# A change to a kernel

A Trainium2 kernel in raw Bass. Each change is traced through the code before it is run; then its result is given, and at the end why.

## The inputs

From the reference program:

~~~python
D_MODEL = 2048
BATCH = 1
SEQ = 256
DEPTH = 1
HEAD_DIM = 128
NSA_HEADS = 8
NSA_KV_GROUPS = 2
NSA_HEADS_PER_GROUP = NSA_HEADS // NSA_KV_GROUPS
NSA_WIDTH = NSA_HEADS * HEAD_DIM
NSA_KV = NSA_KV_GROUPS * HEAD_DIM
NSA_BRANCHES = 3
CMP_BLOCK = 32
CMP_STRIDE = 16
CMP_HIDDEN = 512
SEL_BLOCK = 64
N_SELECT = 16
WINDOW = 512
DIFF_HEADS = 4
DIFF_QK_DIM = 128
DIFF_V_DIM = 2 * DIFF_QK_DIM
DIFF_WIDTH = DIFF_HEADS * DIFF_V_DIM
MIX_WIDTH = NSA_WIDTH + DIFF_WIDTH
IN_SIZES = (NSA_WIDTH,
            NSA_KV, NSA_KV,
            NSA_KV, NSA_KV,
            NSA_KV, NSA_KV,
            NSA_HEADS * NSA_BRANCHES,
            NSA_WIDTH,
            2 * DIFF_HEADS * DIFF_QK_DIM,
            2 * DIFF_HEADS * DIFF_QK_DIM,
            DIFF_WIDTH,
            DIFF_WIDTH)
IN_WIDTH = sum(IN_SIZES)
Q_BLOCK = 128
ROPE_THETA = 10000.0
NORM_EPS = 1e-6
SUBLN_EPS = 1e-5
NEG_INF = -1e30
FORCE_SCORE = 1e9
kernel_name = 'hymba_nsa_diffattn_hybrid'
def setup_inputs(seed: int = 0) -> dict:
    key = jax.random.key(seed)
    ks = jax.random.split(key, 16)
    f32 = jnp.float32
    nrm = lambda k, shape, s: jax.random.normal(k, shape, f32) * s
    return {
        'x': nrm(ks[0], (BATCH, SEQ, D_MODEL), 1.0),
        'norm_w': 1.0 + nrm(ks[1], (DEPTH, D_MODEL), 0.01),
        'w_in': nrm(ks[2], (DEPTH, D_MODEL, IN_WIDTH), D_MODEL ** -0.5),
        'cmp_pos': nrm(ks[3], (DEPTH, CMP_BLOCK, HEAD_DIM), 0.1),
        'cmp_k_w1': nrm(ks[4], (DEPTH, CMP_BLOCK * HEAD_DIM, CMP_HIDDEN), (CMP_BLOCK * HEAD_DIM) ** -0.5),
        'cmp_k_w2': nrm(ks[5], (DEPTH, CMP_HIDDEN, HEAD_DIM), CMP_HIDDEN ** -0.5),
        'cmp_v_w1': nrm(ks[6], (DEPTH, CMP_BLOCK * HEAD_DIM, CMP_HIDDEN), (CMP_BLOCK * HEAD_DIM) ** -0.5),
        'cmp_v_w2': nrm(ks[7], (DEPTH, CMP_HIDDEN, HEAD_DIM), CMP_HIDDEN ** -0.5),
        'lam_q1': nrm(ks[8], (DEPTH, DIFF_QK_DIM), 0.1),
        'lam_k1': nrm(ks[9], (DEPTH, DIFF_QK_DIM), 0.1),
        'lam_q2': nrm(ks[10], (DEPTH, DIFF_QK_DIM), 0.1),
        'lam_k2': nrm(ks[11], (DEPTH, DIFF_QK_DIM), 0.1),
        'subln_w': 1.0 + nrm(ks[12], (DEPTH, DIFF_V_DIM), 0.01),
        'w_out': nrm(ks[13], (DEPTH, MIX_WIDTH, D_MODEL), MIX_WIDTH ** -0.5),
        'final_norm_w': 1.0 + nrm(ks[14], (D_MODEL,), 0.01),
    }
def setup_inputs(seed=0):
    import zlib
    import numpy as np
    out = dict(_drawn_inputs(seed))
    spreads = {}
    factors = {'norm_w': 8.0,
     'cmp_pos': 5.129,
     'lam_q1': 2.807,
     'lam_k1': 3.762,
     'lam_q2': 2.878,
     'subln_w': 8.0,
     'final_norm_w': 5.568}
    for name, (base, spread) in spreads.items():
        noise = np.random.default_rng([zlib.crc32(name.encode()), seed]).standard_normal(out[name].shape)
        drawn = base * np.exp(spread * noise) if base else spread * noise
        out[name] = __import__('jax').numpy.asarray(drawn.astype(out[name].dtype))
    for name, factor in factors.items():
        out[name] = (out[name] * factor).astype(out[name].dtype)
    return out
~~~

## The kernel

This version passes the check below. Parts that the changes do not touch are left out, as marked.

~~~python
from contextlib import ExitStack
import numpy as np
import concourse.bass as bass
from concourse import mybir
P = 128
D_MODEL, SEQ, HEAD = 2048, 256, 128
TT = SEQ // P
KT = D_MODEL // P
CH = 4
NB = 512
CMP_BLOCK, CMP_STRIDE, CMP_HIDDEN = 32, 16, 512
N_CMP = (SEQ - CMP_BLOCK) // CMP_STRIDE + 1
NC = 16
SCALE = float(HEAD) ** -0.5
NEG = -1e30
NORM_EPS, SUBLN_EPS = 1e-6, 1e-5
LAMBDA_INIT = 0.8 - 0.6
THETA = 10000.0
COLS = {}
_at = 0
for _n, _w in (("qa", 1024), ("kc", 256), ("vc", 256), ("ks", 256), ("vs", 256), ("kw", 256), ("vw", 256),
               ("gate", 24), ("za", 1024), ("qb", 1024), ("kb", 1024), ("vb", 1024), ("zb", 1024)):
    COLS[_n] = (_at, _w)
    _at += _w
N_GATE = 24
BLOCKS = [("kc", "vc"), ("ks", "kw"), ("vs", "vw"), ("qa", 0), ("qa", 1), ("qb", 0), ("kb", 0), ("qb", 1),
          ("kb", 1), ("vb", 0), ("vb", 1), ("za", 0), ("za", 1), ("zb", 0), ("zb", 1)]
N_IN = len(BLOCKS)
N_OUT = D_MODEL // NB
# ... lines 30 to 37 stand in the diff
LAST = {s[:2]: c for c, s in enumerate(STREAM)}
HALVED = [c for c, s in enumerate(STREAM) if s[0] not in ("ck", "cv")]
PLACE = {c: i for i, c in enumerate(HALVED)}
# ... lines 41 to 68 stand in the diff
C_N = 492
def unit_a(u):
    return u // 2, 1 + u % 2
def program(nc, stream, w_gate, xT, x, norm_w, cmp_pos, ck_w2, cv_w2, lam, subln_w, final_w, consts, out):
    f32, f32r, bf16 = mybir.dt.float32, mybir.dt.float32r, mybir.dt.bfloat16
    ALU, ACT, AX = mybir.AluOpType, mybir.ActivationFunctionType, mybir.AxisListType
    with ExitStack() as ctx:
        base = (nc.sbuf_base + 31) // 32 * 32
        top = [base]
        def region(n):
            top[0] += n
            return top[0] - n
        def sb(name, shape, dt=f32, at=None):
            n = int(np.prod(shape[1:])) * (2 if dt == bf16 else 4)
            return nc.alloc_sbuf_tensor_at(name, shape, dt, offset=region((n + 31) // 32 * 32) if at is None else at)
# ... lines 84 to 90 stand in the diff
        wlo = sb("wlo", [P, SPLIT, CH * NB], f32r)
        r1, r2, r3 = region(32768), region(16384), region(8192)
        r_e, r_p = region(6144), region(6144)
        r_s = region(8192)
        stage = sb("stage", [P, TT, NB], at=r_s)
        stage2 = sb("stage2", [P, TT, NB], at=r_s + 4096)
        sq = sb("sq", [P, D_MODEL], at=r_s)
        const = sb("const", [P, C_N])
        const16 = sb("const16", [P, 2 * P], bf16)
        small = sb("small", [P, 64])
        gate = sb("gate", [P, TT, N_GATE])
        kcmpT = sb("kcmpT", [P, 2 * NC])
        nw = sb("nw", [P, KT])
# ... lines 104 to 110 stand in the diff
        qbT = sb("qbT", [P, 8, SEQ], at=r1)
        kbT = sb("kbT", [P, 8, SEQ], at=r1 + 8192)
        vb = sb("vb_hi", [P, TT, 1024], f32r, at=r1 + 16384)
        ob = sb("ob", [P, TT, 1024], at=r1 + 24576)
        vbd = sb("vbd", [P, 2, P], at=r1 + 24576)
        pcT = sb("pcT", [P, TT, P], at=r1 + 24576 + 4096)
        cs = sb("cs", [P, TT, 8, NC], at=r1 + 24576 + 5120)
        ce = sb("ce", [P, TT, 8, NC], at=r1 + 24576 + 6144)
        fw = sb("fw", [P, D_MODEL], at=r1 + 16384)
        xTs = sb("xTs", [P, KT, SEQ], at=r2)
        warm = sb("warm", [P, P], bf16, at=r2 - 256)
        qaT = sb("qaT", [P, 8, SEQ], at=r2)
        kaT = sb("kaT", [P, 4, SEQ], at=r2 + 8192)
        va = sb("va_hi", [P, TT, NB], f32r, at=r2 + 12288)
        vb_lo = sb("vb_lo", [P, TT, 1024], f32r, at=r2)
        subw = sb("subw", [P, 2 * HEAD], at=r2 + 15360)
# ... lines 127 to 132 stand in the diff
        e0 = sb("e0", [P, 4, P], at=r_e)
        e1 = sb("e1", [P, 4, SEQ], at=r_e + 2048)
        gwf = sb("gwf", [P, KT, N_GATE], at=r_e)
        gw = sb("gw", [P, KT, 32], at=r_e + 4 * KT * N_GATE)
        pT = sb("pT_hi", [P, 3, NB], f32r, at=r_p)
        junk = sb("junk", [P, 2, NB], at=r_p)
        kvcT = sb("kvcT", [P, 4, SEQ], at=r_p)
        zT = [sb("zT0", [P, 4, SEQ], at=r1), sb("zT1", [P, 4, SEQ], at=r1 + 4096)] + [sb("zT2", [P, 4, SEQ], at=r_e)] * 2
        assert top[0] <= nc.sbuf_usable_end, (top[0], nc.sbuf_usable_end)
        cos = const[:, C_COS:C_COS + 128].rearrange("p (t d) -> p t d", t=TT)
        sin = const[:, C_SIN:C_SIN + 128].rearrange("p (t d) -> p t d", t=TT)
        ident = const[:, C_ID:C_ID + 128]
        cadd = const[:, C_CADD:C_CADD + 32].rearrange("p (t n) -> p t n", t=TT)
        c01 = const[:, C_C01:C_C01 + 32].rearrange("p (t n) -> p t n", t=TT)
        sel4 = const[:, C_SEL:C_SEL + 32]
        parity = const[:, C_HM:C_HM + 2]
        half = const[:, C_HALF:C_HALF + 4]
        ident16, mask16 = const16[:, 0:P], const16[:, P:2 * P]
        rstd, nrstd, ssq = small[:, 0:2], small[:, 2:4], small[:, 4:6]
        nmax, sums, coef = small[:, 6:14], small[:, 14:22], small[:, 22:30]
        nlam, lamd = small[:, 30:31], small[:, 32:34]
        ssb, rsb = small[:, 34:38], small[:, 38:42]
        ssy, rsy = small[:, 42:50], small[:, 50:52]
        ssyt, ssyl = small[:, 52:54], small[:, 54:58]
        posT = sb("posT", [P, CMP_BLOCK])
        cstat = sb("cstat", [P, 2, TT * 8])
        assert top[0] <= nc.sbuf_usable_end, (top[0], nc.sbuf_usable_end)
        def bank(name, n=1):
            return ctx.enter_context(nc.psum_tensor(name, [P, n, NB] if n > 1 else [P, NB], f32))
        acc = [bank(f"acc{i}") for i in range(3)]
        S = bank("S", 3)
# ... lines 164 to 170 left out
        raw_in = [sem(f"raw_in{i}") for i in range(RAW)]
        row_in = [sem(f"row_in{i}") for i in range(ROW_RAW)]
# ... lines 173 to 176 left out
        nw_in, warm_ready, x_in, const_in, subw_in, fw_in, w2_in, gw_in, lam_in = (
            sem(n) for n in ("nw_in", "warm_ready", "x_in", "const_in", "subw_in", "fw_in", "w2_in", "gw_in", "lam_in"))
        h_hi, h_lo = sem("h_hi"), sem("h_lo")
        first_hi, first_lo = sem("first_hi"), sem("first_lo")
        x_squared, rstd_steps, tables = sem("x_squared"), sem("rstd_steps"), sem("tables")
# ... lines 182 to 184 left out
        kvc_turned, kvc_taken = sem("kvc_turned"), sem("kvc_taken")
        heads_turned, z_turned = sem("heads_turned"), sem("z_turned")
        mask_ready = sem("mask_ready")
        blk_zero, blk_sum = sem("blk_zero"), sem("blk_sum")
        hid_done, hid_taken, hid_turned, hid_act = (sem(n) for n in ("hid_done", "hid_taken", "hid_turned", "hid_act"))
        cmp_out, kcmp_ready, vbd_ready = sem("cmp_out"), sem("kcmp_ready"), sem("vbd_ready")
        gw_ready, g_done, g_taken, g_turned, g_exp = (
            sem(n) for n in ("gw_ready", "g_done", "g_taken", "g_turned", "g_exp"))
        lam_sums, lam_exp = sem("lam_sums"), sem("lam_exp")
        scores_done, max_ready, exp_done, probs_ready = (
            sem(n) for n in ("scores_done", "max_ready", "exp_done", "probs_ready"))
        probs_turned, pT_hi_ready, pT_lo_ready, pv_done, o_taken = (
            sem(n) for n in ("probs_turned", "pT_hi_ready", "pT_lo_ready", "pv_done", "o_taken"))
        cs_done, cs_masked, cs_shift, ce_done, pc_ready, pc_turned, pcT_ready, pc_taken = (
            sem(n) for n in ("cs_done", "cs_masked", "cs_shift", "ce_done", "pc_ready", "pc_turned", "pcT_ready", "pc_taken"))
        ob_squared, ob_rstd, ob_ready = (sem(n) for n in ("ob_squared", "ob_rstd", "ob_ready"))
        zb_ready, mix_f, mix_hi, mix_lo = (sem(n) for n in ("zb_ready", "mix_f", "mix_hi", "mix_lo"))
        y_squared, yw_ready, y_sum, y_rstd, y_out_s, y_out_v = (
            sem(n) for n in ("y_squared", "yw_ready", "y_sum", "y_rstd", "y_out_s", "y_out_v"))
        y_half, y_last, yw_last, half_done = (sem(n) for n in ("y_half", "y_last", "yw_last", "half_done"))
        stored, vstep, pstep = sem("stored"), sem("vstep"), sem("pstep")
        READERS = {b: "v" for b in range(N_IN + N_OUT)}
        READERS.update({0: "vs", 2: "sv", 9: "sv", 10: "sv", 11: "s", 12: "s", 13: "s", 14: "s"})
        def reads(engine, uses):
            return sum(engine in READERS[n // TT] for n in range(uses))
# ... lines 210 to 215 stand in the diff
        def turned(b):
            return SQ // 2 * ROPE.index(b)
        def ends(c):
            return c in LAST.values()
        def wait_used(eng, c):
            if c in (K_END, V_END):
                eng.wait_ge(hid_done, 1 + (STREAM[c][0] == "cv"))
            elif ends(c):
                eng.wait_ge(acc_done, TT * (block_of(c) + 1))
            else:
                eng.wait_ge(chunk_used, sum(not ends(i) for i in range(c + 1)))
        def firsts(c, k):
            return sum(c2 < c or (c2 == c and k2 <= k) for c2, k2, n in W_PIECES if k2 + n < CH)
        def x_piece(eng, p):
            k, n = X_PIECES[p]
            eng.dma_start(xTs[:, k:k + n, :], xT[:, k:k + n, :]).then_inc(xT_in[p], 16)
        block = ctx.enter_context(nc.Block())
        @block.sync
        def _(sp):
            for i, (c, k, n) in enumerate(W_PIECES):
                if (c, k) in ((0, 0), (2, 0)):
                    x_piece(sp, 0 if c == 0 else 3)
                sp.dma_start(raw[:, c, k * NB:(k + n) * NB], stream[c, :, k * NB:(k + n) * NB]).then_inc(w_in[i], 16)
            x_piece(sp, 4)
            x_piece(sp, 5)
            for c in LOADS:
                if c in ROW_PLACE:
# ... lines 243 to 249 stand in the diff
                sp.wait_ge(lo_ready, n - RAW + 1)
                if c == RELOAD:
                    sp.wait_ge(pv_done, TT * N_UNITS)
                    sp.dma_start(x_nat[:, :, :], x.rearrange("(t p) d -> p t d", p=P)).then_inc(x_in, 16)
                sp.dma_start(raw[:, n % RAW, :], stream[c, :, :]).then_inc(raw_in[n % RAW], 16)
                if RAW < c <= RAW + TT:
                    t = c - RAW - 1
                    sp.dma_start(x_nat[:, t, :], x[t * P:(t + 1) * P, :]).then_inc(x_in, 16)
            for n in (1, 0, 2, 3):
                if n:
                    sp.wait_ge(y_out_v, n)
                else:
                    sp.wait_ge(y_out_s, 1)
                sp.dma_start(out[0:P, n * NB:(n + 1) * NB], x_nat[:, 0, n * NB:(n + 1) * NB]).then_inc(stored, 16)
            sp.wait_ge(y_out_v, N_OUT)
            sp.wait_ge(y_out_s, TT)
            sp.dma_start(out[P:2 * P, 0:2 * NB], x_nat[:, 1, 0:2 * NB]).then_inc(stored, 16)
            sp.wait_ge(stored, 16 * (N_OUT + 2))
        @block.gpsimd
        def _(pool):
            def link(ins):
                link.n += 1
                ins.then_inc(pstep, 1)
                pool.wait_ge(pstep, link.n)
            link.n = 0
# ... lines 275 to 284 left out
            pool.wait_ge(x_squared, TT)
# ... lines 286 to 303 left out
            for b in ROPE:
# ... lines 305 to 326 left out
        def _(act):
# ... lines 328 to 332 left out
            def split_hi(c):
                n = PLACE[c]
                act.wait_ge(raw_in[n % RAW], 16 * (n // RAW))
                wait_used(act, HALVED[n - SPLIT])
                act.activation(whi[:, n % SPLIT, :], raw[:, n % RAW, :], ACT.Copy).then_inc(hi_ready, 1)
            def split_hi_piece(i):
                c, k, n = W_PIECES[i]
                act.wait_ge(w_in[i], 16)
                if c >= SPLIT and k == 0:
                    wait_used(act, c - SPLIT)
                act.activation(whi[:, c % SPLIT, k * NB:(k + n) * NB], raw[:, c, k * NB:(k + n) * NB], ACT.Copy)\
                    .then_inc(hi_ready if k + n == CH else first_hi, 1)
            def h_hi_piece(k):
                act.activation(hT[0][:, k, :], xTs[:, k, :], ACT.Copy, scale=nw[:, k:k + 1]).then_inc(h_hi, 1)
            def x_hi(c, i):
                if c in H_AT:
                    k = CH * H_AT[c] + i
                    for p, (k0, _) in enumerate(X_PIECES):
# ... lines 351 to 353 left out
            def start(c):
                for i in range(CH):
                    x_hi(c, i)
                    for p, (c2, k2, _) in enumerate(W_PIECES):
# ... lines 358 to 376 left out
            def take_hid(k):
                act.wait_ge(hid_done, k + 1)
# ... lines 379 to 457 left out
            act.dma_start(posT[:, :], cmp_pos).then_inc(const_in, 16)
            start(1)
            def take(c, t):
                for b in (2, 9, 10):
                    if c == LAST["in", b]:
                        take_v(b, t)
                for b in range(11, N_IN):
                    if c == LAST["in", b]:
                        silu_z(b, t)
            for c in range(N_CHUNKS):
                take(c - 1, 1)
                for u in range(N_UNITS):
                    if c == UNIT_AT[u] + 4:
                        take_pT(u)
                if c + 2 < 4:
                    start(c + 2)
                elif c in PLACE and PLACE[c] + 2 < len(HALVED):
                    for i in range(CH):
                        x_hi(c + 2, i)
                    split_hi(HALVED[PLACE[c] + 2])
                if c == 4:
                    act.dma_start(gwf[:, :, :], w_gate).then_inc(gw_in, 16)
                if c == HEADS_AT[0] + 1:
                    take_kvc()
# ... lines 482 to 488 stand in the diff
                        if t:
                            act.wait_ge(x_squared, t)
                        act.activation(sq[:, :], x_nat[:, t, :], ACT.Square, accum_out=ssq[:, t:t + 1])\
                            .then_inc(x_squared, 1)
                if c == 6:
                    act.wait_ge(rstd_steps, 2)
                    take_vc()
                if c == GATE_AT + 1:
                    act.wait_ge(g_done, 1)
                    act.activation(gT[:, :], O[:, 1, 0:SEQ], ACT.Copy).then_inc(g_taken, 1)
                if c == GATE_TURN + 1:
                    act.wait_ge(g_turned, 1)
# ... lines 501 to 506 stand in the diff
                    take_hid(0)
                if c == HID_TURN[0] + 1:
                    silu_hid(0)
                if c == KEYS_AT + 1:
                    act.wait_ge(cmp_out, 1)
# ... lines 512 to 523 stand in the diff
                for u in range(N_UNITS):
                    if c == UNIT_AT[u] + 1:
                        exps(u)
                if c == UNIT_AT[1] + 5:
                    take_oa(0)
                if c == UNIT_AT[3] + 5:
                    take_oa(1)
                for u in range(N_A, N_UNITS):
                    if c == UNIT_AT[u] + 5:
                        square_ob(u)
                if c == UNIT_AT[5]:
                    act.wait_ge(pv_done, TT * N_A)
                    act.dma_start(subw[:, :], subln_w.partition_broadcast(P)).then_inc(subw_in, 16)
                if c == UNIT_AT[-1] + 6:
                    act.wait_ge(pv_done, TT * N_UNITS)
                    act.dma_start(fw[:, :], final_w.partition_broadcast(P)).then_inc(fw_in, 16)
                for b in range(11, N_IN):
                    if c == MIX_AT[b]:
                        mix_hi_part(b)
                for n in range(N_OUT - 1):
                    if c == LAST["out", n] + 2:
                        for t in range(TT):
                            square_y(n, t)
                take(c, 0)
            for t in range(TT):
# ... lines 549 to 555 left out
        def _(dve):
# ... lines 557 to 562 left out
            def split_lo(c):
                n = PLACE[c]
                dve.wait_ge(hi_ready, n + 1)
                dve.tensor_tensor(wlo[:, n % SPLIT, :], raw[:, n % RAW, :], whi[:, n % SPLIT, :].bitcast(f32), ALU.subtract)\
                    .then_inc(lo_ready, 1)
            def x_lo(c, i):
                if c in H_AT:
                    k = CH * H_AT[c] + i
# ... lines 571 to 573 left out
            def start(c):
                for i in range(CH):
                    x_lo(c, i)
                    for c2, k2, n in W_PIECES:
                        if (c2, k2) == (c, i):
                            last = k2 + n == CH
# ... lines 580 to 584 left out
                            dve.tensor_tensor(wlo[:, c % SPLIT, at], raw[:, c, at], whi[:, c % SPLIT, at].bitcast(f32),
# ... lines 586 to 589 left out
            def rope(b, t):
                n = ROPE.index(b)
# ... lines 592 to 595 left out
                if n > 1:
                    dve.wait_ge(heads_turned, turned(ROPE[n - 1]))
# ... lines 598 to 617 left out
            def turn_heads(b, rows):
                n = ROPE.index(b)
                if rows[0] == 0:
# ... lines 621 to 623 left out
                    if b == 5:
                        dve.wait_ge(hid_done, 2)
# ... lines 626 to 648 left out
            def take_v_lo(b, t):
# ... lines 650 to 652 left out
                if b == 2:
                    dve.wait_ge(x_squared, TT)
# ... lines 655 to 729 left out
            def take(c, t):
                for b in ROPE[1:]:
                    if c == LAST["in", b]:
                        rope(b, t)
                for b in (2, 9, 10):
                    if c == LAST["in", b]:
                        take_v_lo(b, t)
                for n in range(N_OUT - 1):
                    if c == LAST["out", n]:
# ... lines 739 to 741 left out
            for c in range(N_CHUNKS):
                take(c - 1, 1)
                if c == LAST["in", Z[-1]] + 1:
                    gate_ob(Z[-1])
                    turn_z(Z[-1], range(0, 2))
                if c == VALUES_AT + 1:
# ... lines 748 to 760 left out
                    dve.wait_ge(tables, 2 * TT)
                    for t in range(TT):
                        rope(0, t)
                if c + 2 < 4:
                    start(c + 2)
                elif c in PLACE and PLACE[c] + 2 < len(HALVED):
                    for i in range(CH):
                        x_lo(c + 2, i)
                    split_lo(HALVED[PLACE[c] + 2])
                if c + 2 == RELOAD:
                    dve.wait_ge(x_in, 16 * TT + 16)
                if c == LAST["in", Z[-1]] + 2:
                    turn_z(Z[-1], range(2, 4))
                for k, w in enumerate(("ck", "cv")):
                    if c == (8, 13)[k]:
                        dve.wait_ge(kvc_taken, TT)
                        dve.wait_ge(blk_zero, 2)
                        src = bass.AP(kvcT, kvcT[:, 2 * k:2 * k + 2, :].offset,
                                      [list(kvcT[:, :, :].ap[0]), [1, CMP_BLOCK], [SEQ, 2], [CMP_STRIDE, N_CMP]])
                        dve.tensor_tensor(blkf[w][:, :, :, 0:N_CMP], src,
                                          posT[:, :].unsqueeze(2).unsqueeze(3).to_broadcast([P, CMP_BLOCK, 2, N_CMP]),
                                          ALU.add).then_inc(blk_sum, 1)
                if c == 7:
                    dve.wait_ge(gw_in, 16)
                    dve.wait_ge(blk_zero, 3)
# ... lines 786 to 792 stand in the diff
                    dve.tensor_reduce(lamd, lamp[:, :, :], AX.X, ALU.add).then_inc(lam_sums, 1)
                if c == GATE_TURN + 2:
# ... lines 795 to 800 stand in the diff
                    cst = cs[:, :, :, :].rearrange("p t h n -> p (t h) n")
                    dve.wait_ge(cs_done, TT)
                    for t in range(TT):
                        dve.tensor_tensor(cs[:, t, :, :], S[:, 0, t * P:(t + 1) * P].rearrange("p (h n) -> p h n", h=8),
                                          cadd[:, t:t + 1, :].to_broadcast([P, 8, NC]), ALU.add).then_inc(cs_masked, 1)
                    dve.wait_ge(cs_masked, TT)
# ... lines 807 to 813 stand in the diff
                    link(dve.reciprocal(cstat[:, 1, :], cstat[:, 0, :]))
                    c3 = cstat[:, 1, :].rearrange("p (t h) -> p t h", t=TT)
                    g0 = gate[:, :, :].rearrange("p t (h b) -> p t h b", b=3)[:, :, :, 0]
                    link(dve.tensor_tensor(c3, c3, g0, ALU.mult))
                    for t in range(TT):
                        last = dve.tensor_tensor(ce[:, t, :, :], ce[:, t, :, :], c01[:, t:t + 1, :].to_broadcast([P, 8, NC]),
                                                 ALU.mult)
                    link(last)
                    dve.tensor_tensor(cet, cet, cstat[:, 1, :].unsqueeze(2).to_broadcast([P, TT * 8, NC]), ALU.mult)\
                        .then_inc(pc_ready, 1)
                for u in range(N_UNITS):
                    if c == UNIT_AT[u] + 1:
                        maxes(u)
                    if c == UNIT_AT[u] + 2:
                        (weights if u < N_A else weights_b)(u)
                for u in range(N_A, N_UNITS):
                    if c == UNIT_AT[u] + 5:
                        take_ob(u)
                for b in ROPE[1:]:
                    if c == HEADS_AT[b]:
                        turn_heads(b, range(0, 2))
                    if c == HEADS_AT[b] + 1:
                        turn_heads(b, range(2, 4))
                for b in Z:
                    if c == Z_AT[b] and b < Z[-1]:
# ... lines 839 to 880 left out
        def _(pe):
            shared = {"units": 0, "pT": 0}
            def products(c, tiles=(0, 1)):
                kind, _, j = STREAM[c]
# ... lines 885 to 887 left out
                s = PLACE[c] % SPLIT
                if c in H_AT:
                    pe.wait_ge(h_hi, CH * (j + 1))
                    pe.wait_ge(h_lo, CH * (j + 1))
# ... lines 892 to 896 left out
                for t in tiles:
# ... lines 898 to 901 left out
                    for i in range(CH):
                        k = CH * j + i
# ... lines 904 to 915 left out
            def last_products(c, t):
                n, s = TT * block_of(c) + t, PLACE[c] % SPLIT
                banks_free()
                for h, (to, first, done) in enumerate(((acc_bank(n)[:, 0:NB // 2], False, half_done),
                                                       (S[:, 0, 0:NB // 2], True, acc_done))):
                    at = slice(h * NB // 2, (h + 1) * NB // 2)
                    for i in range(CH):
                        k = CH * STREAM[c][2] + i
                        xh, xl = (m[:, k % 8, t * P:(t + 1) * P] for m in mixT[k // 8])
                        wh, wl = (w[:, s, i * NB:(i + 1) * NB][:, at] for w in (whi, wlo))
                        pe.matmul(to, xh, wh, start=first and i == 0, stop=False)
                        pe.matmul(to, xh, wl, start=False, stop=False)
                        last = pe.matmul(to, xl, wh, start=False, stop=k == KT - 1)
                    last.then_inc(done, 1)
            def first_products(c):
                _, b, j = STREAM[c]
                for i in range(CH):
                    k = CH * j + i
                    piece = [(c2, k2, n) for c2, k2, n in W_PIECES if (c2, k2) == (c, i)]
                    wh, wl = (w[:, c % SPLIT, i * NB:(i + 1) * NB] for w in (whi, wlo))
                    xh, xl = ([h[:, k, t * P:(t + 1) * P] for t in range(TT)] for h in hT)
                    pe.wait_ge(h_hi, k + 1)
                    for _, k2, n in piece:
                        pe.wait_ge(hi_ready if k2 + n == CH else first_hi, c + 1 if k2 + n == CH else firsts(c, k2))
                    for t in range(TT):
                        pe.matmul(acc_bank(TT * b + t), xh[t], wh, start=k == 0, stop=False)
                    pe.wait_ge(h_lo, k + 1)
                    for t in range(TT):
                        pe.matmul(acc_bank(TT * b + t), xl[t], wh, start=False, stop=False)
                    for _, k2, n in piece:
                        pe.wait_ge(lo_ready if k2 + n == CH else first_lo, c + 1 if k2 + n == CH else firsts(c, k2))
                    for t in range(TT):
                        last = pe.matmul(acc_bank(TT * b + t), xh[t], wl, start=False, stop=False)
                last.then_inc(chunk_used, 1)
            def products_cmp(c):
# ... lines 951 to 963 stand in the diff
                if shared["units"]:
                    pe.wait_ge(exp_done, 8 * shared["units"])
                if shared["pT"]:
                    pe.wait_ge(pT_lo_ready, 3 * shared["pT"])
            def turn_kvc():
                pe.wait_ge(const_in, 32)
                for t in range(TT):
                    pe.wait_ge(rope_ready, t + 1)
                    pe.wait_ge(acc_read["s"], t + 1)
                    for h in range(4):
                        last = pe.transpose(S[:, 1 + t, h * P:(h + 1) * P], stage[:, t, h * P:(h + 1) * P], ident)
                    last.then_inc(kvc_turned, 1)
            def gate_products():
                pe.wait_ge(gw_ready, 1)
                for k in range(KT):
                    i = k % 4
                    last = pe.matmul(O[32 * i:32 * (i + 1), 1, 0:SEQ], gw[:, k, :], xTs[:, k, :], start=k < 4,
                                     stop=k >= KT - 4, tile_position=(0, 32 * i))
                last.then_inc(g_done, 1)
            def turn_gates():
                pe.wait_ge(g_taken, 1)
                pe.wait_ge(kvc_taken, TT)
                banks_free()
                for t in range(TT):
# ... lines 988 to 1016 left out
            def cmp_scores(t):
                if t == 0:
                    banks_free()
                    pe.wait_ge(kcmp_ready, 1)
                    pe.wait_ge(heads_turned, turned(4))
                for h in range(8):
                    for i in range(4):
                        last = pe.matmul(S[32 * i:32 * (i + 1), 0, (8 * t + h) * NC:(8 * t + h + 1) * NC],
                                         qaT[:, h, t * P + 32 * i:t * P + 32 * (i + 1)],
                                         kcmpT[:, (h // 4) * NC:(h // 4 + 1) * NC], start=True, stop=True,
                                         tile_position=(0, 32 * i))
                last.then_inc(cs_done, 1)
            def turn_cmp():
                banks_free()
                pe.wait_ge(pc_ready, 1)
                for t in range(TT):
                    last = pe.transpose(S[:, 0, t * P:(t + 1) * P], ce[:, t, :, :].rearrange("p h n -> p (h n)"), ident)
                last.then_inc(pc_turned, 1)
            def scores(u):
                if u < N_A:
                    g, br = unit_a(u)
                    maps = [(qaT[:, 4 * g + i, :], kaT[:, 2 * (br - 1) + g, :]) for i in range(4)]
                else:
                    maps = [(qbT[:, 4 * m + 2 * (u - N_A) + h, :], kbT[:, 4 * m + 2 * (u - N_A) + h, :])
                            for m in range(2) for h in range(2)]
                banks_free()
                if u == 0:
                    pe.wait_ge(g_exp, TT)
                pe.wait_ge(heads_turned, turned({0: 3, 1: 3, 2: 4, 3: 4}.get(u, 8)))
                for t in range(TT):
                    w = (t + 1) * P
                    for i, (q, k) in enumerate(maps):
                        dst = S[:, 0, i * P:(i + 1) * P] if t == 0 else S[:, 1 + i // 2, (i % 2) * SEQ:(i % 2 + 1) * SEQ]
                        last = pe.matmul(dst, q[:, t * P:(t + 1) * P], k[:, 0:w], start=True, stop=True)
                    last.then_inc(scores_done, 1)
                shared["units"] = u + 1
            def turn_probs(u):
                a = u < N_A
                banks_free()
                if u == 0:
                    pe.wait_ge(cs_masked, TT)
                if u == 1:
                    pe.wait_ge(pcT_ready, 1)
                before = sum(8 if v < N_A else 4 for v in range(u))
                for k, (t, kt) in enumerate(((0, 0), (1, 0), (1, 1))):
                    n = 4 if a else 2
                    pe.wait_ge(probs_ready, before + n * (t + 1))
                    e = e0 if t == 0 else e1
                    for i in range(n):
                        last = pe.transpose(S[:, k, i * P:(i + 1) * P], e[:, i, kt * P:(kt + 1) * P], ident)
                    last.then_inc(probs_turned, 1)
                shared["pT"] = u + 1
            def pv_a(u):
                g, br = unit_a(u)
                first, lastu = u % 2 == 0, u % 2 == 1
                if u == 0:
                    pe.wait_ge(vbd_ready, 1)
                    pe.wait_ge(acc_read["v"], reads("v", TT * 3))
                if u == 2:
                    pe.wait_ge(o_taken, TT)
                for t in range(TT):
                    for kt in range(t + 1):
                        pe.wait_ge(pT_lo_ready, 3 * u + t + kt + 1)
                        vh, vl = (v[:, kt, (2 * (br - 1) + g) * P:(2 * (br - 1) + g + 1) * P] for v in (va, va_lo))
                        pe.matmul(O[:, t, :], vh, pT[:, t + kt, :], start=first and kt == 0, stop=False)
                        pe.matmul(O[:, t, :], vh, pT_lo[:, t + kt, :], start=False, stop=False)
                        last = pe.matmul(O[:, t, :], vl, pT[:, t + kt, :], start=False, stop=False)
                    if first:
                        last.then_inc(pv_done, 1)
                if lastu:
                    pe.wait_ge(pcT_ready, 1)
                    for n, (t, i) in enumerate(((0, 0), (1, 2), (0, 1), (1, 3), (0, 2), (1, 0), (0, 3), (1, 1))):
# ... lines 1089 to 1112 left out
                            pe.matmul(dst, ph, vh, start=kt == 0, stop=False)
                            pe.matmul(dst, ph, vl, start=False, stop=False)
                            last = pe.matmul(dst, pl, vh, start=False, stop=kt == t)
                    last.then_inc(pv_done, 1)
            pe.wait_ge(warm_ready, 1)
            for i in range(WARM_UP):
                pe.matmul(acc_bank(0)[:, 0:P], warm[:, :], warm[:, :], start=True, stop=True)
            for c in range(N_CHUNKS - SPLIT):
                if STREAM[c][0] in ("ck", "cv"):
                    products_cmp(c)
                else:
                    products(c)
                if c == HEADS_AT[0]:
                    turn_kvc()
                if c == GATE_AT:
                    gate_products()
                if c == GATE_TURN:
                    turn_gates()
                for k in range(2):
                    if c == HID_TURN[k]:
                        turn_hid(k)
                if c == CMP_SCORES_AT:
                    for t in range(TT):
                        cmp_scores(t)
                if c == KEYS_AT:
# ... lines 1138 to 1144 stand in the diff
                        turn_probs(u)
                    if c == UNIT_AT[u] + 4:
                        (pv_a if u < N_A else pv_b)(u)
                for u in range(N_UNITS):
                    if c == UNIT_AT[u]:
                        scores(u)
            for t in range(TT):
                for c in range(N_CHUNKS - SPLIT, N_CHUNKS - t):
                    products(c, (t,))
            last_products(N_CHUNKS - 1, 1)
def _tables():
    f = np.float32
    pos = np.arange(SEQ, dtype=f)
    inv = f(THETA) ** (-np.arange(0, HEAD, 2, dtype=f) / f(HEAD))
    ang = (pos[:, None] * inv[None, :]).astype(f)
    c = np.zeros((P, C_N), f)
    rows = lambda a: a.reshape(TT, P, -1).transpose(1, 0, 2).reshape(P, -1)
    c[:, C_COS:C_COS + 128] = rows(np.cos(ang))
    c[:, C_SIN:C_SIN + 128] = rows(np.sin(ang))
    c[:, C_ID:C_ID + P] = np.eye(P, dtype=f)
    n = np.arange(NC)
    seen = (n * CMP_STRIDE + CMP_BLOCK - 1 <= np.arange(SEQ)[:, None]) & (n < N_CMP)
    c[:, C_CADD:C_CADD + 32] = rows(np.where(seen, 0.0, NEG).astype(f))
    c[:, C_C01:C_C01 + 32] = rows(seen.astype(f))
    c[:, C_SEL:C_SEL + 32] = np.tile(np.eye(32, dtype=f), (4, 1))
# ... lines 1170 to 1172 left out
def kernel(x, norm_w, w_in, cmp_pos, cmp_k_w1, cmp_k_w2, cmp_v_w1, cmp_v_w2, lam_q1, lam_k1, lam_q2, lam_k2,
# ... lines 1174 to 1178 left out
    def cols(name, part=None):
        at, w = COLS[name]
        return w_in[:, at:at + w] if part is None else w_in[:, at + part * NB:at + (part + 1) * NB]
    def chunks(w):
        return w.reshape(-1, CH, P, NB).transpose(0, 2, 1, 3).reshape(-1, P, CH * NB)
    parts = {("in", b): chunks(np.concatenate([cols(s[0]), cols(s[1])], axis=1) if isinstance(s[1], str) else cols(*s))
             for b, s in enumerate(BLOCKS)}
    parts["ck", 0], parts["cv", 0] = chunks(a(cmp_k_w1)[0]), chunks(a(cmp_v_w1)[0])
    parts.update({("out", n): chunks(w_out[:, n * NB:(n + 1) * NB]) for n in range(N_OUT)})
    tiles = lambda w: a(w.reshape(-1, P, w.shape[-1]).transpose(1, 0, 2))
    arrays = {
        "stream": a(np.stack([parts[k, b][j] for k, b, j in STREAM])),
# ... lines 1191 to 1197 left out
        "lam": a(np.stack([a(v)[0] for v in (lam_q1, lam_k1, lam_q2, lam_k2)])),
# ... lines 1199 to 1208 left out
~~~

## The check

Each version is built for the chip and then run in the instruction-level simulator with its race detector on. The run must end, and the outputs must be finite and agree with the reference within bounds. A version can fail by a data race, a semaphore race, a deadlock, NaN or inf, wrong values, a read of memory that it has not written, or a refusal by the build. The simulator fills memory that was never written with NaN and refuses most reads of bytes that still belong to an earlier tile.

## Change 1, to the kernel above

~~~diff
--- before.py
+++ after.py
@@ -30,8 +30,9 @@
 _in = [("in", b, j) for b in range(N_IN) for j in range(KT // CH)]
 _cmp = [(w, 0, j) for w in ("ck", "cv") for j in range(CMP_BLOCK // CH)]
 STREAM = [("in", b, j) for b, j in ((0, 0), (1, 0), (0, 1), (1, 1), (0, 2), (0, 3), (1, 2), (1, 3))] + _in[8:9]
-for _i in range(0, 16, 2):
-    STREAM += _in[9 + max(_i - 1, 0):10 + _i] + _cmp[_i:_i + 2]
+for _i in range(0, 16, 4):
+    STREAM += _in[9 + max(_i - 3, 0):10 + _i] + _cmp[_i:_i + 4]
+STREAM += _in[22:24]
 STREAM += _in[24:]
 STREAM += [("out", n, j) for n in range(N_OUT) for j in range(KT // CH)]
 N_CHUNKS = len(STREAM)
@@ -41,28 +42,29 @@
 ROWS = [c for c, s in enumerate(STREAM) if s[0] in ("ck", "cv")]
 ROW_PLACE = {c: i for i, c in enumerate(ROWS)}
 ROPE = [0, 1, 3, 4, 5, 6, 7, 8]
-HEADS_AT = {b: {0: 7, 5: LAST["in", b] + 3}.get(b, LAST["in", b] + 2) for b in ROPE}
+HEADS_AT = {b: {0: 7}.get(b, LAST["in", b] + 2) for b in ROPE}
 Z = [11, 12, 13, 14]
 Z_AT = {b: LAST["in", b] + 1 for b in Z}
 MIX_AT = {b: LAST["in", b] + (2 if b == 14 else 3) for b in Z}
 Q_BLOCKS = (3, 4, 5, 7)
 SQ = 32
-GATE_AT, GATE_TURN = 9, 13
-CMP_SCORES_AT = 42
+GATE_AT, GATE_TURN = 9, 17
+CMP_SCORES_AT, CMP_PROBS_AT = 39, 42
 UNIT_AT = [40, 44, 48, 52, 56, 60]
 N_UNITS = len(UNIT_AT)
 N_A = 4
 K_END, V_END = LAST["ck", 0], LAST["cv", 0]
-HID_TURN, KEYS_AT, VALUES_AT = (K_END + 2, CMP_SCORES_AT), K_END + 6, CMP_SCORES_AT + 1
+HID_TURN, KEYS_AT, VALUES_AT = (K_END + 4, CMP_SCORES_AT), K_END + 12, CMP_SCORES_AT + 2
+LAM_AT = V_END + 2
 H_AT = {0: 0, 2: 1, 4: 2, 5: 3}
 W_PIECES = [(0, i, 1) for i in range(4)] + [(c, i, 2) for c in (1, 2, 3) for i in (0, 2)]
 X_PIECES = [(0, 1), (1, 1), (2, 2), (4, 4), (8, 4), (12, 4)]
 WARM_UP = 40
 RELOAD = 72
-RAW, SPLIT, ROW_RAW = 4, 3, 2
-LOADS = HALVED[RAW:9] + ROWS[:ROW_RAW]
+RAW, SPLIT, ROW_RAW = 4, 3, 4
+LOADS = HALVED[RAW:9] + ROWS[:2] + HALVED[9:12] + ROWS[2:4]
 for _i in range(0, len(ROWS), ROW_RAW):
-    _n = sum(c < ROWS[_i] for c in HALVED) + RAW + 1
+    _n = sum(c < ROWS[_i] for c in HALVED) + RAW + 2
     LOADS += [c for c in HALVED[:_n] if c >= RAW and c not in LOADS] + ROWS[_i + ROW_RAW:_i + 2 * ROW_RAW]
 LOADS += [c for c in HALVED[RAW:] if c not in LOADS]
 C_COS, C_SIN, C_ID, C_CADD, C_C01, C_SEL, C_HM, C_HALF = 0, 128, 256, 384, 416, 448, 480, 488
@@ -84,7 +86,7 @@
         r_x = region(4 * TT * D_MODEL)
         x_nat = sb("x_nat", [P, TT, D_MODEL], at=r_x)
         pT_lo = sb("pT_lo", [P, 3, NB], f32r, at=r_x)
-        va_lo = sb("va_lo", [P, TT, NB], f32r, at=r_x + 4 * 3 * NB)
+        va_lo = sb("va_lo", [P, TT, NB], f32r, at=r_x + 12288)
         hT = [sb("hT_hi", [P, KT, SEQ], f32r), sb("hT_lo", [P, KT, SEQ], f32r)]
         raw = sb("raw", [P, RAW, CH * NB])
         whi = sb("whi", [P, SPLIT, CH * NB], f32r)
@@ -104,7 +106,8 @@
         r1b = r1 + 16896
         blkf = {"ck": sb("kblkf", [P, CMP_BLOCK, 2, NC], at=r1b), "cv": sb("vblkf", [P, CMP_BLOCK, 2, NC], at=r1 + 24576)}
         hid = sb("hid", [P, CMP_HIDDEN], at=r1 + 28672)
-        row_raw = sb("row_raw", [P, ROW_RAW, CH * NB], at=r1)
+        row_raw = sb("row_raw", [P, 2, CH * NB], at=r1)
+        row_x = sb("row_x", [P, 6 * NB], at=r_x)
         hidT = sb("hidT", [P, 4, 2 * NC], at=r1b + 2048)
         hidT8 = sb("hidT8", [P, 4, 8, NC], at=r1b + 2560)
         gT = sb("gT", [P, SEQ], at=r1b + 4608)
@@ -127,6 +130,7 @@
         mixT = [[sb("mixA_hi", [P, 8, SEQ], f32r, at=r2), sb("mixA_lo", [P, 8, SEQ], f32r, at=r2 + 8192)],
                 [sb("mixB_hi", [P, 8, SEQ], f32r, at=r1), sb("mixB_lo", [P, 8, SEQ], f32r, at=r1 + 8192)]]
         w2 = {"ck": sb("w2k", [P, 4, HEAD], at=r3), "cv": sb("w2v", [P, 4, HEAD], at=r3 + 2048)}
+        row_3 = sb("row_3", [P, 2 * NB], at=r3 + 4096)
         lamv = sb("lamv", [P, 4, HEAD], at=r3 + 4096)
         lamp = sb("lamp", [P, 2, HEAD], at=r3 + 6144)
         oaT = sb("oaT", [P, TT, 8, P], at=r3)
@@ -210,6 +214,15 @@
         def values(b, t):
             at = slice(0, NB) if b == 2 else slice((b - 9) * NB, (b - 8) * NB)
             return [m[:, t, at] for m in ((va, va_lo) if b == 2 else (vb, vb_lo))]
+        def row_parts(c):
+            n = ROW_PLACE[c] % ROW_RAW
+            if n < 2:
+                return [row_raw[:, n, :]]
+            return [row_x[:, 0:4 * NB]] if n == 2 else [row_x[:, 4 * NB:], row_3[:, :]]
+        def row_of(c, i):
+            parts = row_parts(c)
+            n = CH // len(parts)
+            return parts[i // n][:, i % n * NB:(i % n + 1) * NB]
         def block_of(c):
             kind, b, _ = STREAM[c]
             return b if kind == "in" else N_IN + b
@@ -243,7 +256,12 @@
                     m = ROW_PLACE[c]
                     if m >= ROW_RAW:
                         wait_used(sp, ROWS[m - ROW_RAW])
-                    sp.dma_start(row_raw[:, m % ROW_RAW, :], stream[c, :, :]).then_inc(row_in[m % ROW_RAW], 16)
+                    if m == 2:
+                        sp.wait_ge(x_squared, TT)
+                    parts = row_parts(c)
+                    w = CH * NB // len(parts)
+                    for i, part in enumerate(parts):
+                        sp.dma_start(part, stream[c, :, i * w:(i + 1) * w]).then_inc(row_in[m % ROW_RAW], 16)
                     continue
                 n = PLACE[c]
                 sp.wait_ge(hi_ready, n - RAW + 1)
@@ -482,7 +500,6 @@
                 if c == 7:
                     act.dma_start(w2["ck"][:, :, :], ck_w2).then_inc(w2_in, 16)
                     act.dma_start(w2["cv"][:, :, :], cv_w2).then_inc(w2_in, 16)
-                    act.dma_start(lamv[:, :, :], lam.partition_broadcast(P)).then_inc(lam_in, 16)
                 if c == 5:
                     act.wait_ge(x_in, 16 * TT)
                     for t in range(TT):
@@ -501,6 +518,7 @@
                     for t in range(TT):
                         act.activation(gate[:, t, :], S[:, 1, 32 * t:32 * t + N_GATE], ACT.Exp, scale=nrstd[:, t:t + 1])\
                             .then_inc(g_exp, 1)
+                if c == LAM_AT + 8:
                     act.wait_ge(lam_sums, 1)
                     act.activation(lamd, lamd, ACT.Exp).then_inc(lam_exp, 1)
                 if c == K_END + 1:
@@ -512,12 +530,15 @@
                     act.activation(kcmpT[:, :], O[:, 0, P:P + 2 * NC], ACT.Copy).then_inc(kcmp_ready, 1)
                 if c == V_END + 1:
                     take_hid(1)
+                if c == LAM_AT:
+                    act.wait_ge(hid_done, 2)
+                    act.dma_start(lamv[:, :, :], lam.partition_broadcast(P)).then_inc(lam_in, 16)
                 if c == HID_TURN[1] + 1:
                     silu_hid(1)
                 if c == CMP_SCORES_AT + 2:
                     act.wait_ge(cs_shift, 1)
                     act.activation(ce[:, :, :, :], cs[:, :, :, :], ACT.Exp).then_inc(ce_done, 1)
-                if c == CMP_SCORES_AT + 5:
+                if c == CMP_PROBS_AT + 5:
                     act.wait_ge(pc_turned, 1)
                     act.activation(pcT[:, :, :], S[:, 0, 0:SEQ].rearrange("p (t q) -> p t q", t=TT), ACT.Copy)\
                         .then_inc(pcT_ready, 1)
@@ -786,7 +807,7 @@
                     dve.wait_ge(nw_in, 16)
                     dve.tensor_tensor(gw[:, :, 0:N_GATE], gwf[:, :, :], nw[:, :].unsqueeze(2).to_broadcast([P, KT, N_GATE]),
                                       ALU.mult).then_inc(gw_ready, 1)
-                if c == 11:
+                if c == LAM_AT + 7:
                     dve.wait_ge(lam_in, 16)
                     lv = lamv[:, :, :].rearrange("p (m s) d -> p m s d", m=2)
                     link(dve.tensor_tensor(lamp[:, :, :], lv[:, :, 0, :], lv[:, :, 1, :], ALU.mult))
@@ -795,6 +816,7 @@
                     dve.wait_ge(g_exp, TT)
                     link(dve.tensor_scalar(gate[:, :, :], gate[:, :, :], 1.0, None, ALU.add))
                     link(dve.reciprocal(gate[:, :, :], gate[:, :, :]))
+                if c == LAM_AT + 11:
                     dve.wait_ge(lam_exp, 1)
                     link(dve.scalar_tensor_tensor(nlam, lamd[:, 1:2], -LAMBDA_INIT, lamd[:, 0:1], ALU.add, ALU.subtract))
                 if c == CMP_SCORES_AT + 1:
@@ -807,7 +829,7 @@
                     link(dve.tensor_reduce(cstat[:, 0, :], cst[:, :, 0:N_CMP], AX.X, ALU.max))
                     dve.tensor_tensor(cst, cst, cstat[:, 0, :].unsqueeze(2).to_broadcast([P, TT * 8, NC]), ALU.subtract)\
                         .then_inc(cs_shift, 1)
-                if c == CMP_SCORES_AT + 3:
+                if c == CMP_PROBS_AT:
                     cet = ce[:, :, :, :].rearrange("p t h n -> p (t h) n")
                     dve.wait_ge(ce_done, 1)
                     link(dve.tensor_reduce(cstat[:, 0, :], cet[:, :, 0:N_CMP], AX.X, ALU.add))
@@ -951,13 +973,13 @@
                 kind, _, j = STREAM[c]
                 k = 0 if kind == "ck" else 1
                 m = ROW_PLACE[c]
-                pe.wait_ge(row_in[m % ROW_RAW], 16 * (m // ROW_RAW + 1))
+                pe.wait_ge(row_in[m % ROW_RAW], 16 * len(row_parts(c)) * (m // ROW_RAW + 1))
                 if j == 0:
                     pe.wait_ge(blk_sum, k + 1)
                 for i in range(CH):
                     last = pe.matmul(O[32 * i:32 * (i + 1), k, :],
                                      blkf[kind][:, CH * j + i, :, :].rearrange("p g n -> p (g n)"),
-                                     row_raw[:, m % ROW_RAW, i * NB:(i + 1) * NB], start=j == 0, stop=j == CMP_BLOCK // CH - 1,
+                                     row_of(c, i), start=j == 0, stop=j == CMP_BLOCK // CH - 1,
                                      tile_position=(0, 32 * i))
                 last.then_inc(hid_done if ends(c) else chunk_used, 1)
             def banks_free():
@@ -1138,7 +1160,7 @@
                     cmp_keys()
                 if c == VALUES_AT:
                     cmp_values()
-                if c == CMP_SCORES_AT + 4:
+                if c == CMP_PROBS_AT + 4:
                     turn_cmp()
                 for u in range(N_UNITS):
                     if c == UNIT_AT[u] + 3:
~~~

### Trace

1. The diff in order.
 - STREAM: ck/cv chunks now come in runs of four, and `_in[22:24]` follows.
 - Constants: `HEADS_AT`, `GATE_TURN` 17, `CMP_SCORES_AT` 39, new `CMP_PROBS_AT` 42, `HID_TURN`, `KEYS_AT`, `VALUES_AT`, `LAM_AT`, `ROW_RAW` 4, `LOADS`.
 - Buffers: `va_lo` moves to `r_x + 12288`; new `row_x` lies at `r_x` and `row_3` at `r3 + 4096`; `row_raw` keeps two slots.
 - Helpers `row_parts` and `row_of`; SP row loads in one or two DMAs per slot, with an `x_squared` wait at m == 2.
 - ACT: the `lamv` load and `lam_exp` move later; `pcT` is keyed on `CMP_PROBS_AT`.
 - DVE: lam steps move to `LAM_AT` + 7 and + 11; the compressed-probability step moves to `CMP_PROBS_AT`.
 - PE: `products_cmp` waits for `16 * len(row_parts(c))` per round; `turn_cmp` moves to `CMP_PROBS_AT + 4`.

2. Chunk numbers. Chunks 0 to 8 are unchanged and 9 is in(2,1). ck 0-3 are 10-13, in 14-17, ck 4-7 are 18-21, in 22-25, cv 0-3 are 26-29, in 30-33, cv 4-7 are 34-37, and block 5 ends with 38 and 39. Block 6 is 40-43. So K_END = 21, V_END = 37, HID_TURN = (25, 39), KEYS_AT = 33, VALUES_AT = 41, LAM_AT = 39. HEADS_AT[3] = 25, HEADS_AT[4] = 33, HEADS_AT[5] = 41. N_CHUNKS stays 92.

3. Could `LOADS` block SP? HALVED[9..11] are chunks 9, 14, 15. The last waits `lo_ready` 8, which DVE supplies at iteration 5. Row 2 then waits `x_squared` 2, from ACT iteration 5, whose `x_in` loads were issued at chunks 5 and 6. At `_i` = 0, `_n` = 10 + 6 = 16: HALVED[15] waits `lo_ready` 12, supplied at iteration 9. ROWS[4] then waits for chunk 10, whose row is already loaded. At `_i` = 4, `_n` = 20: HALVED[19] waits `lo_ready` 16, from iteration 17, ahead of chunk 18. At `_i` = 8, `_n` = 24: `lo_ready` 20 comes at iteration 25. No cycle appears.

4. Are the split slots counted correctly? Slot 3 has two parts, [P, 1024] each, and both DMAs add 16 to `row_in[3]`. PE waits 32, 64, 96, 128. The next pair is issued only after `wait_used(sp, ROWS[m - ROW_RAW])`, so a full count means both landed. The Trainium skill's DMA page warns about two DMAs sharing a semaphore when partial counts can fill a wait; here every wait is for the whole total. `row_of(c, i)` gives `parts[i // 2]`, columns 0 or 512, width 512: legal shapes.

5. Does `row_x` trample live bytes? It covers r_x to r_x + 12288, inside `x_nat`. The m == 2 wait comes after both Square reads of `x_nat`, and m == 3 follows on SP. `va_lo` is 2 × 512 × 4 = 4096 bytes at 12288..16384, disjoint from `row_x`. `pT_lo` covers 6144 bytes of `row_x`, but takes data from unit 0's turned probabilities at PE iteration 43, after the cv products of iteration 37 in PE order. These close.

6. `row_3` shares bytes with `lamv` and `lamp`. The `lamv` DMA now follows `act.wait_ge(hid_done, 2)`, issued when the last cv product completes. `lamp` is reduced at DVE 46, exponentiated at ACT 47 after `lam_sums`, and `take_oa(0)`, which comes at ACT 49, follows. `nlam` at DVE 50 precedes the b units at 56. That order holds.

7. `cs` lies at r1 + 29696, inside `hid`. `turn_hid(1)` runs at PE 39 ahead of `cmp_scores` in the same iteration, and DVE waits `cs_done` 2. The Trainium skill's tensor-engine page states that MATMULs complete in program order, so the transposes have read `hid`.

8. Now the S bank. `cmp_scores(t)` at PE 39 writes `S[:, 0, ...]`, columns 0-127 for t = 0 and 128-255 for t = 1. DVE at iteration `CMP_SCORES_AT + 1` = 40 reads `S[:, 0, t * P:(t + 1) * P]` and increments `cs_masked`. Before the change this ran at 42/43, after unit 0's `scores` at 40 and before its `turn_probs` at 43, which holds `pe.wait_ge(cs_masked, TT)`. Now UNIT_AT[0] = 40 comes after 39. What does the next S[:, 0] writer wait for?

9. That writer is `scores(0)` at PE iteration 40: for t == 0, `dst = S[:, 0, i * P:(i + 1) * P]`, i = 0..3, all 512 columns of the bank. Its waits are `banks_free()`, `g_exp` 2, and `heads_turned` at `turned(3)`. `shared["units"]` and `shared["pT"]` are both 0, so `banks_free()` emits nothing. `g_exp` comes from ACT iteration 18. `turned(3)` = 16 × 2 = 32 was met long before; `cmp_scores` already waited for the larger `turned(4)` = 48. None depends on `cs_masked`.

10. Could `products(40)`, which precedes it on PE, supply the order? Its split data for chunk 40 is made by ACT and DVE at iteration 38, as `split_lo(HALVED[PLACE[38] + 2])`. Its accumulator waits are left out; the needed reads for uses 12 and 13 of three banks are uses 9 and 10, `rope(4, 1)` and `rope(5, 0)`, both issued by DVE before iteration 40's cs code. Even `rope(5, 1)` stands at the top of iteration 40, ahead of the read. No other PE item is scheduled at 40: VALUES_AT is 41, `turn_probs(0)` is 43.

11. So DVE's two reads and PE's four matmuls into the same bank have no semaphore path from read to write. The PE-side `cs_masked` wait stands three chunks too late. The Trainium skill's PSUM page says the chip does not arbitrate a PE write against a VectorE read of one bank and quadrant; it raises a collision. The long `products(40)` may usually let DVE finish first, but duration is not an ordering.

12. Remaining chain: `cs_shift` at DVE 40, `ce` at ACT 41, probabilities at DVE 42, `turn_cmp` at PE 46, `pcT` at ACT 47, `turn_probs(1)` at PE 47. No deadlock there.

13. Weighing: loads, row slots and the lam move all close. The unordered pair on S bank 0 exists on every schedule for a detector that follows semaphores. The forecast is a data race between the DVE reads of the compressed scores and `scores(0)`; wrong values would come only if timing let the overwrite win.

Verdict before the run: it fails with a data race (chance of passing: 5 in 100).

### Result

The version failed with a data race.

~~~text
PsumBankConflict: PSUM bank conflict (core 0): PE WRITE(S) and the earlier DVE READ(S) both use PSUM bank 3, partitions 0-31, and nothing orders them: the earlier instruction is DVE instruction #141 and engine PE is only synchronized with DVE instructions through #135.
Prior Instruction I-1250 : DVE TensorTensor out=[dt.float32@cs_80_set+128:[[256, 128], [1, 128]]] in=[dt.float32@S_set+128:[[1536, 128], [1, 128]], dt.float32@const_60_set+400:[[492, 128], [0, 8], [1, 16]]] op=AluOpType.add  update:S[cs_masked]++1
Current Instruction I-2836 :  PE Matmult wait:S[heads_turned]>=32 out=[dt.float32@S_set:[[1536, 128], [1, 128]]] in=[dt.float32@kaT_86_set:[[1024, 128], [1, 128]], dt.float32@qaT_85_set:[[2048, 128], [1, 128]]] start_tensor_calc=True stop_tensor_calc=True tile_size=(128, 128) tile_position=(0, 0) 
~~~

## Trying a fix

Steps 8 to 11 of the trace found this fault: DVE #141, I-1250, is the t = 1 read of the compressed scores, offset 128 of S. PE I-2836 is the first matmul of `scores(0)`, waiting only `heads_turned` >= 32; PE is ordered only through #135. The `cs_masked` wait belongs before that write.

~~~diff
--- before.py
+++ after.py
@@ -1065,4 +1065,5 @@
                 if u == 0:
                     pe.wait_ge(g_exp, TT)
+                    pe.wait_ge(cs_masked, TT)
                 pe.wait_ge(heads_turned, turned({0: 3, 1: 3, 2: 4, 3: 4}.get(u, 8)))
                 for t in range(TT):
~~~

`cs_masked` reaches 2 only when both DVE reads have completed, so every write of `scores(0)` follows them. DVE's reads need `cs_done` from PE iteration 39, and its preceding work needs nothing from `scores(0)`, so no cycle appears. The later wait in `turn_probs(0)` becomes redundant and harmless. The left-out body of `turn_hid` likely uses O; if it uses S, a second race could show, and that is the main risk. Chance of passing: 84 in 100.

The patched version passed the check.

The pass confirms that the missing order was PE behind the two DVE reads; the patched version was not run on a chip. The patch cures the fault, and gives up the overlap of `scores(0)` with those reads; its t = 1 matmuls, in the other banks of S, wait too. "waiting only `heads_turned` >= 32" is short: `scores(0)` also waits `g_exp`. The `turn_hid` risk was a guess at left-out lines, and no race showed.

## Why change 1 failed

Deciding rule: the Trainium skill's PSUM page wants two engines ordered per bank and quadrant, whatever the columns. It gives an overlap there as `PSUM_COLLISION` with wrong read data, so a chip would be harmed when the two overlap (not run).

In the passing kernel `cmp_scores` came at 42, after `scores(0)`, so the next writer of the bank in the printed lines was `turn_probs(0)`, which held the wait.

The trace in hindsight. The forecast was right. Steps 8 and 9 decided it: they found the moved DVE read and listed the waits of `scores(0)`.

Step 13 is false in "wrong values would come only if timing let the overwrite win": by the PSUM page a colliding read mostly returns wrong data even at disjoint columns, and the named pair is disjoint.

Step 10 rested on accumulator waits that are left out and inferred uses 9 and 10. The message settles that doubt, since it finds no order between the pair. The patched version's simulator pass raises nothing against the loads, row slots, lam move and later probability chain of steps 3 to 7 and 12.

To carry over. When a change moves a step that uses a PSUM bank past another engine's use of the same bank and quadrant, find the uses that now stand next to it and check that a wait orders each pair, even where the columns differ.
